# A change to a kernel

A Trainium2 kernel in raw Bass. Each change is traced through the code before it is run; then its result is given, and at the end why.

## The inputs

From the reference program:

~~~python
D_MODEL = 1024
BATCH = 1
SEQ = 512
DEPTH = 2
N_META = 16
S5_WIDTH = 512
S5_GROUP = 16
S5_GROUPS = S5_WIDTH // S5_GROUP
S5_STATE = 64
DT_MIN = 1e-3
DT_MAX = 1e-1
LRU_WIDTH = 512
LRU_HEADS = 8
LRU_HEAD_DIM = LRU_WIDTH // LRU_HEADS
CONV_WIDTH = 4
LRU_C = 8.0
N_BRANCH = 2
D_IN = S5_WIDTH + 2 * LRU_WIDTH + N_BRANCH * D_MODEL
DENSE_FF = 3 * D_MODEL
N_EXPERTS = 8
TOP_K = 2
EXPERT_FF = 3 * D_MODEL // 2
MOE_BLOCK = 256
N_DENSE = (DEPTH + 1) // 2
N_MOE = DEPTH // 2
EPS = 1e-6
kernel_name = "hybrid_s5_rglru_gated_moe_trunk"
~~~

The reference program's inputs, by name, type and shape:

~~~text
x: float32 [1, 512, 1024]
meta_tokens: float32 [16, 1024]
mix_norm: float32 [2, 1024]
w_in: float32 [2, 1024, 3584]
merge_bias: float32 [2, 2048]
s5_lambda_re: float32 [2, 32, 64]
s5_lambda_im: float32 [2, 32, 64]
s5_log_dt: float32 [2, 32]
s5_b_re: float32 [2, 32, 64, 16]
s5_b_im: float32 [2, 32, 64, 16]
s5_c_re: float32 [2, 32, 16, 64]
s5_c_im: float32 [2, 32, 16, 64]
s5_d: float32 [2, 512]
s5_w_glu: float32 [2, 512, 512]
s5_b_glu: float32 [2, 512]
s5_w_proj: float32 [2, 512, 1024]
lru_conv_w: float32 [2, 4, 512]
lru_conv_b: float32 [2, 512]
lru_w_rgate: float32 [2, 8, 64, 64]
lru_b_rgate: float32 [2, 512]
lru_w_igate: float32 [2, 8, 64, 64]
lru_b_igate: float32 [2, 512]
lru_lambda: float32 [2, 512]
lru_w_proj: float32 [2, 512, 1024]
w_out: float32 [2, 1024, 1024]
ffn_norm: float32 [2, 1024]
dense_w_gate: float32 [1, 1024, 3072]
dense_w_up: float32 [1, 1024, 3072]
dense_w_down: float32 [1, 3072, 1024]
router_w: float32 [1, 1024, 8]
router_b: float32 [1, 8]
moe_w_gate: float32 [1, 8, 1024, 1536]
moe_w_up: float32 [1, 8, 1024, 1536]
moe_w_down: float32 [1, 8, 1536, 1024]
final_norm: float32 [1024]
~~~

## The kernel

This version passes the check below. Parts that the changes do not touch are left out, as marked.

~~~python
from contextlib import ExitStack
import concourse.bass as bass
from concourse import mybir
F32 = mybir.dt.float32
F32R = mybir.dt.float32r
ALU = mybir.AluOpType
ACT = mybir.ActivationFunctionType
AX_X = mybir.AxisListType.X
P = 128
D = 1024
DK = D // P
META = 16
T = 512 + META
TH = T // 2
LAYERS = 2
W5 = 512
MT = W5 // P
GROUPS, GC, GS = 32, 16, 64
L = P // GC
NC = T // L
GB = 4
NB = GROUPS // GB
PADW = (2 * L - 1) * GC
TAPS = 400
SP2 = LAYERS * GROUPS
FF = 1536
FT = FF // P
EXPERTS = 8
TR = T - META
TOK = 128
# ... lines 31 to 44 stand in the diff
LRU_C = 8.0
UNIT = 8 * P
RING = 3
HALVES = ((0, slice(0, UNIT // 2)), (1, slice(UNIT // 2, UNIT)))
# ... lines 49 to 52 left out
STEP = 6
UNITS = LAYERS * U_MIX + 2 * U_FF
U_MOE = 3 * FT
RAWS, WIDES = 9, 6
AHEAD = 4
HCOLS = 512
CH = FF // HCOLS
ACC_MIX, ACC_FF = 24, 16
# ... lines 61 to 65 left out
NCOL = _at
def build(nc, xT, W, cols_d, s5p, s5m, wg, rw, rb, fg, out, hs_d, u_d, y_d, xg_d, yg_d):
    ctx = ExitStack()
    with ctx:
# ... lines 70 to 74 left out
        def place(name, shape, dt=F32, at=None):
            n = 4
            for s in shape[1:]:
                n *= s
            if at is None:
                start = region(n)
            else:
                start = at[0]
                at[0] += (n + 31) // 32 * 32
                assert at[0] <= at[1], name
            return nc.alloc_sbuf_tensor_at(name, shape, dt, offset=start)
# ... lines 86 to 88 left out
        def sem(name):
            return ctx.enter_context(nc.semaphore(name))
        H = shared(4 * 2 * DK * T)
        h = H()
        hs = place("hs", [P, DK, T], at=h)
        hn = place("hn", [P, DK, T], at=h)
# ... lines 95 to 138 left out
        LR = shared(4 * (14 * T + T + 3 + 8))
# ... lines 140 to 156 left out
        UU = shared(4 * GROUPS * NC)
# ... lines 158 to 160 left out
        rs = place("rs", [P, T], at=[LR()[0] + 4 * 8 * T, LR()[1]])
        cols = place("cols", [P, NCOL])
# ... lines 163 to 174 left out
        ones = place("ones", [P, P])
        ident = place("ident", [P, PADW])
# ... lines 177 to 193 left out
        xth = place("xth", [P, 2, DK, TOK], F32R, at=f)
        xtl = place("xtl", [P, 2, DK, TOK], F32R, at=f)
# ... lines 196 to 198 left out
        hth = place("hth", [P, 2, FT, TOK], F32R, at=f)
        htl = place("htl", [P, 2, FT, TOK], F32R, at=f)
# ... lines 201 to 205 left out
        mwh = [place(f"mwh{i}", [P, UNIT], F32R, at=f) for i in range(WIDES)]
        mwl = [place(f"mwl{i}", [P, UNIT], F32R, at=f) for i in range(WIDES)]
# ... lines 208 to 218 left out
        ev, oneE, extra, incl, ebase, xtmp, rankE, baseE, capE = (place(n, [P, EXPERTS], at=f) for n in
# ... lines 220 to 224 left out
        tabf = place("tabf", [P, EXTRA + 1 + EXPERTS], at=f)
        sf = place("sf", [P, 2, TB], at=f)
        assert f[0] <= LR()[0] + 4 * 3 * T
        f = [LR()[0] + 4 * 3 * T, LR()[1]]
# ... lines 229 to 234 stand in the diff
        yb = place("yb", [TOK, TB, D], at=f)
        f = [xh_at, xh_at + 4 * 2 * DK * T]
        ot = place("ot", [TOK, 2, D], at=f)
        sqt = place("sqt", [TOK, D], at=f)
        assert cursor[0] <= nc.sbuf_usable_end
        acc = ctx.enter_context(nc.psum_tensor("acc", [P, 2, 2, 512], F32))
        side = ctx.enter_context(nc.psum_tensor("side", [P, 4, 512], F32))
# ... lines 242 to 247 left out
        unit_done = [sem(f"unit_done{i}") for i in range(RING)]
        acc_free = [sem(f"acc_free{i}") for i in range(2)]
# ... lines 250 to 265 stand in the diff
        taps_done, taps_ready, turn_ready = sem("taps_done"), sem("taps_ready"), sem("turn_ready")
        p1_done, p2_done, p3_done = sem("p1_done"), sem("p2_done"), sem("p3_done")
# ... lines 268 to 276 stand in the diff
        zero_set, zeroed, tok_done, hn_tok_ready, hs_tok_ready, scattered, gm_landed = (
            sem(n) for n in ("zero_set", "zeroed", "tok_done", "hn_tok_ready", "hs_tok_ready", "scattered", "gm_landed"))
# ... lines 279 to 281 left out
        wide_done = [sem(f"wide_done{i}") for i in range(WIDES)]
        xt_landed = [sem("xt_landed0"), sem("xt_landed1")]
# ... lines 284 to 289 stand in the diff
        ya_in, sum_ready, rms2_ready, sq2_ready, ot_ready = (
            [sem(f"ya_in{t}") for t in range(TB)], sem("sum_ready"), sem("rms2_ready"), sem("sq2_ready"), sem("ot_ready"))
# ... lines 292 to 295 left out
        def col(name, layer, tile):
            at, n = COLS[name]
            return cols[:, at + layer * n + tile:at + layer * n + tile + 1]
        def use(u, more=0):
            return u % RING, u // RING + more
        def halves(x):
# ... lines 302 to 307 stand in the diff
            return x.rearrange("p j c -> p c j")
        def moe_sums(nt, t):
            return acc[:, t, :, :] if nt == 2 else acc[:, :, 1, :]
# ... lines 311 to 316 left out
        def moe_blocks():
            return [(b, BEFORE[b], NT[r], NT[ORDER[b + 1]] if b + 1 < EXPERTS else 0) for b, r in enumerate(ORDER)]
# ... lines 319 to 324 stand in the diff
        def slot_of(k):
# ... lines 326 to 331 left out
        def _(sp):
            sp.dma_start(cols[:, :], cols_d).then_inc(small_landed, 16)
            for m in range(DK):
                sp.dma_start(hs[:, m, :], xT[:, m, :]).then_inc(x_landed, 16)
# ... lines 336 to 373 left out
        def _(pool):
            g = nc.gpsimd
            chain = [0]
            def link(ins):
                chain[0] += 1
                ins.then_inc(pool_chain, 1)
                pool.wait_ge(pool_chain, chain[0])
            def tt(out, a, b, op):
                link(g.tensor_tensor(out, a, b, op))
# ... lines 383 to 393 left out
            t1, t2 = pp["t1"][:, :], pp["t2"][:, :]
# ... lines 395 to 397 left out
            def product(outr, outi, ar, ai, br, bi, x1=t1, x2=t2):
                tt(x1, ar, br, ALU.mult)
                tt(x2, ai, bi, ALU.mult)
                tt(x1, x1, x2, ALU.subtract)
                tt(x2, ar, bi, ALU.mult)
                tt(outi, ai, br, ALU.mult)
                tt(outi, outi, x2, ALU.add)
                link(g.tensor_copy(outr, x1))
# ... lines 406 to 416 left out
            for k in range(2, L + 1):
                product(apr[:, k, :], api[:, k, :], apr[:, k - 1, :], api[:, k - 1, :], apr[:, 1, :], api[:, 1, :])
            for l in range(LAYERS):
                if l:
                    pool.wait_ge(hs_ready, hs_at_norm[1])
                    link(g.memset(zero[:, :], 0.0))
# ... lines 423 to 429 stand in the diff
                    pool.wait_ge(hs_ready, hs_at_norm[2])
# ... lines 431 to 437 left out
                for b in range(NB):
# ... lines 439 to 461 left out
                    for j in range(L):
                        ab = lambda x: x[:, L - 1 - j, gs].unsqueeze(2).to_broadcast(wide)
                        y1, y2 = (v(x[:, j * 64:j * 64 + 64]) for x in (pt1, pt2))
                        g.tensor_tensor(y1, ab(apr), bx[:, :, :], ALU.mult)
                        last = g.tensor_tensor(y2, ab(api), by[:, :, :], ALU.mult)
# ... lines 467 to 480 left out
                    for i in range(1, 7):
# ... lines 482 to 492 left out
                        last = g.tensor_tensor(sinT[:, :, k:k + n], z2, z4, ALU.add)
                        if i < 6:
                            link(last)
                    last.then_inc(tab_ready, 1)
# ... lines 497 to 503 left out
            g.affine_select(out=tri[:, :, :], in_=tri[:, :, :], compare_op=ALU.is_gt, fill=0.0, base=0,
                            pattern=[[1, EXPERTS], [-1, EXPERTS]], channel_multiplier=0).then_inc(const_ready, 1)
            pool.wait_ge(zeroed, ZDMAS * 16)
            pool.wait_ge(slot_ready, 1)
            for t in range(TB):
                pool.wait_ge(hn_tok_ready, t + 1)
                for k in range(2):
# ... lines 511 to 536 stand in the diff
                    pool.wait_ge(ytok_ready, i + (TILES + 1))
                    pool.sem_inc(pool_turn, 1)
                    pool.dma_start(rows(yg_d, at), ytok[:, 0, :]).then_inc(extra_stored, 16)
                    pool.wait_ge(extra_stored, i * 16 + 16)
                    pool.sem_inc(pool_turn, 1)
            for c in range(2):
                pool.wait_ge(y_stored[c], (TILES + 1 - c) // 2 * 16)
# ... lines 544 to 549 left out
        def _(act):
            a = nc.scalar
            chain = [0]
            def link(ins):
                chain[0] += 1
                ins.then_inc(act_chain, 1)
                act.wait_ge(act_chain, chain[0])
            def split_hi(u, more=0):
# ... lines 558 to 562 left out
                for h, cs in HALVES:
                    act.wait_ge(raw_landed[s][h], n * 16 + 16)
                    a.activation(wh[s][:, cs], raw[s][:, cs], ACT.Copy).then_inc(hi_ready[s], 1)
            def arrived(u, more=0):
                s, n = use(u, more)
                act.wait_ge(unit_done[s], n + 1)
            def square(i, m):
# ... lines 570 to 573 left out
                span = slice(META if i == 3 else 0, T)
                a.activation(hn[:, m, span], hs[:, m, span], ACT.Square).then_inc(sq_ready, 1)
            def norm(i):
# ... lines 577 to 583 stand in the diff
                for m in range(DK):
                    act.wait_ge(hn_ready, i * DK + m + 1)
                    a.activation(xh[:, m, :], hn[:, m, :], ACT.Copy).then_inc(xh_ready, 1)
            def lru_pair(l, q):
# ... lines 588 to 592 left out
                for i in range(2):
                    t = l * MT + 2 * q + i
                    a.activation(th[:, i, :], ra[:, i, :], ACT.Tanh, scale=sp8[:, t:t + 1]).then_inc(lru_t, 1)
                act.wait_ge(lru_t, 2 * n + 2)
                for i in range(2):
                    t = l * MT + 2 * q + i
                    a.activation(ra[:, i, :], ra[:, i, :], ACT.Exp, scale=sp8n[:, t:t + 1]).then_inc(lru_a, 1)
                act.wait_ge(lru_m, n + 1)
                a.activation(th[:, :, :], th[:, :, :], ACT.Sqrt).then_inc(lru_r, 1)
            def lru_out(l, q):
                for t in (2 * q, 2 * q + 1):
                    act.wait_ge(yb_ready, l * MT + t + 1)
                    a.activation(ybh[:, t, AT0[l]:T], gg[:, t, AT0[l]:T], ACT.Copy).then_inc(ybh_ready, 1)
            def gate_sigmoid(l, q):
                t, r = q // 2, q % 2
                act.wait_ge(gm_done, l * 8 + q + 1)
                act.wait_ge(u_out, 64 * (l + 1))
# ... lines 610 to 612 left out
                a.activation(halves(dst[:, t % 2, :]), side[:, 2:4, 0:TH], ACT.Sigmoid,
                             bias=col(("b_r", "b_i")[r], l, t)).then_inc(ri_ready, 1)
# ... lines 615 to 770 left out
            for l in range(LAYERS):
                if l:
                    act.dma_start(hs_d[:, DK - 1:DK, :], hs[:, DK - 1:DK, :]).then_inc(hs_saved, 16)
# ... lines 774 to 785 left out
            for t in range(TB):
                act.wait_ge(tok_done, t + 1)
                a.activation(hs_tok[:, t, :].rearrange("p (b c) -> p b c", b=2),
                             side[0:TOK, 2 - t % 2 * 2:4 - t % 2 * 2, :], ACT.Copy).then_inc(hs_tok_ready, 1)
            act.wait_ge(lg_done, 1)
            a.activation(lgt[0:EXPERTS, :], acc[0:EXPERTS, 0, 0, 0:TR], ACT.Copy).then_inc(lgt_ready, 1)
            for t in range(TB):
# ... lines 793 to 796 left out
                a.activation(hn_tok[:, t, :].rearrange("p (b c) -> p b c", b=2),
                             side[0:TOK, 2 - t % 2 * 2:4 - t % 2 * 2, :], ACT.Copy).then_inc(hn_tok_ready, 1)
            def wide_hi_of(b, j):
                w, n = j % WIDES, b * (U_MOE // WIDES) + j // WIDES
# ... lines 801 to 809 stand in the diff
                    act.wait_ge(wide_done[j % WIDES], b * (U_MOE // WIDES) + (j // WIDES + 1))
                for j in range(U_MOE):
                    if j + AHEAD < U_MOE:
                        wide_hi_of(b, j + AHEAD)
                    elif nxt:
                        wide_hi_of(b + 1, j + AHEAD - U_MOE)
                    if j in SILU_AT:
                        c = SILU_AT.index(j)
                        arrived(j)
# ... lines 819 to 836 stand in the diff
                        arrived(U_MOE - 1)
                    x = 0
                    if slack:
                        x = (tb + t) % 2
                        reach(act, y_stored[x], (tb + t) // 2 * 16)
                    else:
                        act.wait_ge(pool_turn, tb * 3 - (TILES * 3 - 1))
                    a.activation(ytok[:, x, :].rearrange("p (b c) -> p b c", b=2), moe_sums(nt, t), ACT.Copy)\
                        .then_inc(ytok_ready, 1)
# ... lines 846 to 853 left out
            with act.If(n_extra > 0):
                for c in range(2):
                    act.wait_ge(y_stored[c], (TILES + 1 - c) // 2 * 16)
# ... lines 857 to 868 left out
        def _(dve):
            v = nc.vector
            chain = [0]
            def link(ins):
                chain[0] += 1
                ins.then_inc(dve_chain, 1)
                dve.wait_ge(dve_chain, chain[0])
            def tt(out, a, b, op):
                return v.tensor_tensor(out, a, b, op)
            def split_lo(u, more=0):
# ... lines 879 to 881 left out
                for h, cs in HALVES:
                    dve.wait_ge(hi_ready[s], n * 2 + (h + 1))
                    tt(wl[s][:, cs], raw[s][:, cs], wh[s][:, cs].bitcast(F32), ALU.subtract).then_inc(lo_ready[s], 1)
            def arrived(u, more=0):
                s, n = use(u, more)
                dve.wait_ge(unit_done[s], n + 1)
# ... lines 888 to 901 stand in the diff
                if i < 3:
                    lower(DK - 1)
            def conv(l, m):
# ... lines 905 to 910 left out
                for k in range(1, 4):
                    last = v.scalar_tensor_tensor(out=xc[:, m, :], in0=xpad[:, k:k + T], scalar=w(k),
# ... lines 913 to 915 left out
                last.then_inc(xc_ready, 1)
            def lru_pair(l, q):
                n = l * 2 + q
                dve.wait_ge(lru_a, 2 * n + 2)
                dve.wait_ge(xc_ready, l * MT + 2 * q + 2)
# ... lines 921 to 944 left out
            def mixer(l, setup=()):
# ... lines 946 to 948 left out
                for k in range(U_IN):
# ... lines 950 to 952 left out
                    b, part = slot_of(k)
# ... lines 954 to 1150 left out
            for l in range(LAYERS):
                if l:
# ... lines 1153 to 1175 left out
                    tt(v2[k], v2[k], v1[k], ALU.subtract).then_inc(d_ready, 1)
# ... lines 1177 to 1194 left out
            mine = total.unsqueeze(2).to_broadcast(we)
            other = total.unsqueeze(1).to_broadcast(we)
            tt(cmp3[k], other, mine, ALU.is_gt)
            link(tt(cmp4[k], other, mine, ALU.is_equal))
# ... lines 1199 to 1216 stand in the diff
            link(tt(slot[k], pos[k], baseE[k].unsqueeze(1).to_broadcast(w8), ALU.add))
            link(tt(big[k], big[k], xtmp[k].unsqueeze(1).to_broadcast(w8), ALU.mult))
# ... lines 1219 to 1237 left out
            link(v.reciprocal(g1[k], g1[k]))
            link(tt(g2[k], g1[k], ex[k], ALU.mult))
            def wide_lo_of(b, j):
# ... lines 1241 to 1256 stand in the diff
                        for t in range(nt):
# ... lines 1258 to 1274 stand in the diff
            for b, tb, nt, nxt in moe_blocks():
                moe_block(b, tb, nt, nxt)
            dve.wait_ge(tab_ready2, 1)
            n_extra = dve.value_load(tab[0:1, 0:1], min_val=0, max_val=EXTRA)
# ... lines 1279 to 1302 left out
        def _(pe):
            mm = nc.tensor.matmul
# ... lines 1305 to 1307 left out
            def unit(u, jobs, more=0, before=None, sums=None, short=False):
# ... lines 1309 to 1311 left out
                for n, (k, a, hi, lo, first, last) in enumerate(jobs):
# ... lines 1313 to 1316 left out
                    for i, (w, x) in enumerate(parts):
                        for b, (t0, t1) in enumerate(spans):
                            out = acc[:, a, b, 0:t1 - t0] if sums is None else sums[a][:, b, 0:t1 - t0]
                            ins = mm(out, w, x[:, t0:t1],
                                     start=first and i == 0, stop=last and i == 2)
# ... lines 1322 to 1337 stand in the diff
                    pe.wait_ge(lo_ready[s], n * 2 + 2)
                for k in range(DK):
                    pe.wait_ge(xl_ready, split + k + 1)
                    for a, (s, _) in enumerate(slots):
                        w_hi, w_lo = (w[s][:, k * P:(k + 1) * P] for w in (wh, wl))
                        for i, (w, x) in enumerate(((w_hi, xh), (w_hi, xl), (w_lo, xh))):
                            for b in range(2):
                                ins = mm(acc[:, a, b, 0:TH], w, x[:, k, b * TH:(b + 1) * TH],
                                         start=k == 0 and i == 0, stop=k == DK - 1 and i == 2)
                        if k == DK - 1:
                            ins.then_inc(unit_done[s], 1)
            def gate_mm(l, q):
                t, r = q // 2, q % 2
                pe.wait_ge(xc_ready, l * MT + t + 1)
# ... lines 1352 to 1355 left out
                for hd in range(2):
                    rows = slice(hd * 64, hd * 64 + 64)
                    for b in range(2):
                        ins = mm(side[rows, 2 + b, 0:TH], gw[rows, r, t, :], xc[rows, t, b * TH:(b + 1) * TH],
                                 start=True, stop=True)
                ins.then_inc(gm_done, 1)
            def mixer(l):
# ... lines 1363 to 1366 left out
                for k in range(2, U_IN):
# ... lines 1368 to 1370 left out
                    b, part = slot_of(k)
# ... lines 1372 to 1374 left out
                    if part == 0:
# ... lines 1376 to 1383 left out
                        for i in range(GB):
                            ins = mm(side[:, 2, TAPS + i * GC:TAPS + (i + 1) * GC], m1t[:, i, :], c1[:, i, :],
# ... lines 1386 to 1390 left out
                        for j in range(L):
                            at = (L - 1 - j) * GC
                            out4 = side[:, 1, :].rearrange("p (g j h) -> p g j h", g=GB, h=GC)[:, :, j, :]
                            ins = mm(out4, ident[:, at:at + P], taps[:, :].rearrange("p (g h) -> p g h", g=GB),
# ... lines 1395 to 1463 left out
            def down(l, u0, e, e_all, last=False):
                more = e * (U_FF // RING)
                for q in range(FT // 3):
                    tiles = [(2 * q + i, k) for i in range(2) for k in range(FT)]
                    for j in range(3):
# ... lines 1469 to 1471 left out
                        pe.wait_ge(fl_ready, e_all * FT + (8 if q == 0 and j == 0 else FT))
# ... lines 1473 to 1485 left out
            for l in range(LAYERS):
                if l:
# ... lines 1488 to 1490 left out
                    def rows_of(src, t, pair):
                        for m in range(DK):
                            ins = nc.tensor.transpose(side[0:TOK, 2 * pair + m // 4, m % 4 * P:(m % 4 + 1) * P],
                                                      src[:, m, META + t * TOK:META + (t + 1) * TOK], ident[:, 0:P])
                        ins.then_inc(tok_done, 1)
                    for t in range(TB):
                        if t == 1:
                            pe.wait_ge(rms_ready, 4)
# ... lines 1499 to 1504 stand in the diff
                        ins = mm(acc[0:EXPERTS, 0, 0, 0:TR], rws[:, m, :], hn[:, m, META:T], start=m == 0, stop=m == DK - 1)
                    ins.then_inc(lg_done, 1)
                    pe.wait_ge(lgt_ready, 1)
                    for t in range(TB):
                        ins = nc.tensor.transpose(acc[0:TOK, 1, 0, t * EXPERTS:(t + 1) * EXPERTS],
                                                  lgt[0:EXPERTS, t * TOK:(t + 1) * TOK], ident[0:EXPERTS, 0:EXPERTS])
                    ins.then_inc(lgt_done, 1)
                    for t in range(TB):
                        pe.wait_ge(*((hn_tok_ready, t - 1) if t >= 2 else (hs_tok_ready, TB - 1 + t)))
                        if t == 2:
# ... lines 1515 to 1517 left out
                            mm(acc[0:TOK, 1, 1, 0:TB * EXPERTS], ones[0:TOK, 0:TOK], sel, start=True, stop=True)\
                                .then_inc(pos_done, 1)
                        rows_of(hn, t, 1 - t % 2)
                    continue
# ... lines 1522 to 1536 stand in the diff
                for j in range(U_MOE):
                    w = j % WIDES
                    pe.wait_ge(wide_lo[w], b * (U_MOE // WIDES) + (j // WIDES + 1))
                    if j < 2 * 4 * CH:
                        c, up, i = j // 8, j // 4 % 2, j % 4
                        for t in range(nt):
                            if i == 0 and not up:
                                if c == 0:
                                    pe.wait_ge(xtl_ready, tb + (t + 1))
                                    reach(pe, ytok_ready, tb - 1 if t == 0 and prev == 2 else tb)
                                else:
                                    pe.wait_ge(silu_ready, hidden_at(tb, nt, c - 1, t) + 1)
                            if i == 0 and up:
                                if c == 0:
                                    reach(pe, ytok_ready, tb)
                                else:
                                    pe.wait_ge(hidden_ready, hidden_at(tb, nt, c - 1, t) + 1)
# ... lines 1554 to 1560 stand in the diff
                            pe.wait_ge(htl_ready, hidden_at(tb, nt, k // 4, nt - 1) + 1)
                        for t in range(nt):
                            if k == 0 and nt == 2:
# ... lines 1564 to 1570 stand in the diff
                    if j in TURN_AT:
                        c = TURN_AT.index(j)
                        for t in range(nt):
                            n, x = hidden_at(tb, nt, c, t), (hidden_at(tb, nt, c, t) if slack else c) % 2
# ... lines 1575 to 1586 stand in the diff
            pe.wait_ge(tab_ready2, 1)
            prev = 0
            for b, tb, nt, nxt in moe_blocks():
                moe_block(b, tb, nt, nxt, prev)
                prev = nt
            n_extra = pe.value_load(tab[0:1, 0:1], min_val=0, max_val=EXTRA)
            with pe.If(n_extra > 0):
# ... lines 1594 to 1599 stand in the diff
NEXT_AT = (28, 31)
# ... lines 1601 to 1611 left out
def layout(inputs):
# ... lines 1613 to 1616 left out
    tiles = lambda v: np.moveaxis(v.reshape(-1, P, *v.shape[1:]), 0, 1)
    arrays["xT"] = tiles(x.T)
    W = np.empty((UNITS + EXPERTS * U_MOE, P, UNIT), np.float32)
    at = [0]
# ... lines 1621 to 1655 left out
    cols = np.empty((P, NCOL), np.float32)
# ... lines 1657 to 1669 left out
    both = [np.concatenate(p, axis=1) for p in ((br, bi), (bi, br), (cr, ci), (ci, cr))]
# ... lines 1671 to 1692 left out
~~~

## The check

Each version is built for the chip and then run in the instruction-level simulator with its race detector on. The run must end, and the outputs must be finite and agree with the reference within bounds. A version can fail by a data race, a semaphore race, a deadlock, NaN or inf, wrong values, a read of memory that it has not written, or a refusal by the build. The simulator fills memory that was never written with NaN and refuses most reads of bytes that still belong to an earlier tile.

## Change 1, to the kernel above

~~~diff
--- before.py
+++ after.py
@@ -31,14 +31,16 @@
 TB = TR // TOK
 AT0 = (0, META)
 NT = (2, 2, 2, 1, 1, 1, 1, 1)
-CAPS = tuple(n * TOK for n in NT)
+HALF = TOK // 2
+CAPS = (2 * TOK, TOK + HALF, TOK + HALF) + (TOK,) * (EXPERTS - 3)
 BASE = tuple(sum(CAPS[:p]) for p in range(EXPERTS))
 ORDER = (3, 0, 4, 1, 5, 2, 6, 7)
 TILES = sum(NT)
 BEFORE = tuple(sum(NT[r] for r in ORDER[:b]) for b in range(EXPERTS))
 WIDE = sum(n == 2 for n in NT)
-EXTRA = 4
-SLOTS = (TILES + EXTRA) * TOK
+EXTRA = 5
+FIRST_EXTRA = sum(CAPS)
+SLOTS = FIRST_EXTRA + EXTRA * TOK
 ZROWS = 8
 U32 = mybir.dt.uint32
 EPS = 1e-6
@@ -229,6 +231,7 @@
         xt = place("xt", [TOK, 2, D], at=f)
         sg = place("sg", [TOK, 2, HCOLS], at=f)
         hb = place("hb", [TOK, 2, HCOLS], at=f)
+        part = place("part", [HALF, 2, HCOLS], at=[UU()[0], UU()[1]])
         ytok = place("ytok", [TOK, 2, D], at=f)
         f = H()
         ya = place("ya", [TOK, TB, D], at=f)
@@ -250,16 +253,16 @@
         x_landed, small_landed = sem("x_landed"), sem("small_landed")
         const_ready = sem("const_ready")
         hs_ready, sq_ready, ss_ready, rms_ready = sem("hs_ready"), sem("sq_ready"), sem("ss_ready"), sem("rms_ready")
+        inv_ready, spread_ready = sem("inv_ready"), sem("spread_ready")
         hn_ready, xh_ready, xl_ready = sem("hn_ready"), sem("xh_ready"), sem("xl_ready")
         hs_saved, hs_back = sem("hs_saved"), sem("hs_back")
         prep_in = sem("prep_in")
         prep_act, prep_dve, prep_pool = sem("prep_act"), sem("prep_dve"), sem("prep_pool")
-        up_ready, u_out, u_in = sem("up_ready"), sem("u_out"), sem("u_in")
-        xp_ready, xc_ready, gg_ready = sem("xp_ready"), sem("xc_ready"), sem("gg_ready")
+        u_out, u_in = sem("u_out"), sem("u_in")
+        xc_ready = sem("xc_ready")
         gm_done, ri_ready = sem("gm_done"), sem("ri_ready")
         lru_a, lru_t, lru_m, lru_r = sem("lru_a"), sem("lru_t"), sem("lru_m"), sem("lru_r")
         yb_ready, ybh_ready, ybl_ready = sem("yb_ready"), sem("ybh_ready"), sem("ybl_ready")
-        gates_ready = sem("gates_ready")
         pb_landed = [sem("pb_landed0"), sem("pb_landed1")]
         wg_landed = sem("wg_landed")
         m1t_ready, tab_ready, c_ready = sem("m1t_ready"), sem("tab_ready"), sem("c_ready")
@@ -268,9 +271,9 @@
         m_act, m_dve, m2_ready, rot_ready = sem("m_act"), sem("m_dve"), sem("m2_ready"), sem("rot_ready")
         ys_ready, y_out, y_in = sem("ys_ready"), [sem("y_out0"), sem("y_out1")], [sem("y_in0"), sem("y_in1")]
         y1_ready, y1h_ready, y1l_ready = sem("y1_ready"), sem("y1h_ready"), sem("y1l_ready")
-        sg_ready, y2_ready, y2h_ready, y2l_ready = sem("sg_ready"), sem("y2_ready"), sem("y2h_ready"), sem("y2l_ready")
+        y2_ready, y2h_ready, y2l_ready = sem("y2_ready"), sem("y2h_ready"), sem("y2l_ready")
         mg_ready = sem("mg_ready")
-        g_ready, f_ready, fh_ready, fl_ready = sem("g_ready"), sem("f_ready"), sem("fh_ready"), sem("fl_ready")
+        f_ready, fh_ready, fl_ready = sem("f_ready"), sem("fh_ready"), sem("fl_ready")
         lgt_ready, lgt_done = sem("lgt_ready"), sem("lgt_done")
         lg_done, ex_ready, d_ready, mask_ready, pos_done, slot_ready, tab_ready2 = (
             sem(n) for n in ("lg_done", "ex_ready", "d_ready", "mask_ready", "pos_done", "slot_ready", "table_ready"))
@@ -284,6 +287,7 @@
         xt_turned, xth_ready, xtl_ready = (sem(n) for n in ("xt_turned", "xth_ready", "xtl_ready"))
         silu_ready, hidden_ready, hidden_turned, hth_ready, htl_ready = (
             sem(n) for n in ("silu_ready", "hidden_ready", "hidden_turned", "hth_ready", "htl_ready"))
+        upper_ready, part_ready = sem("upper_ready"), sem("part_ready")
         y_first, ytok_ready, extra_stored = sem("y_first"), sem("ytok_ready"), sem("extra_stored")
         pool_turn = sem("pool_turn")
         y_stored = [sem("y_stored0"), sem("y_stored1")]
@@ -302,6 +306,13 @@
             return x.rearrange("p (b c) -> p b c", b=2)
         def live(l, x):
             return x[:, META:T] if l else halves(x)
+        def span_of(i):
+            return META if i == 3 else 0
+        def quarter(i):
+            return (T - span_of(i)) // 4
+        def spread(i):
+            w = 2 * quarter(i)
+            return acc[:, 0, 1, 0:2 * w].rearrange("p (b c) -> p b c", b=2) if i == 3 else side[:, 2:4, 0:w]
         def summed(l, pair):
             return pair[:, 0, 0:TR] if l else pair[:, :, 0:TH]
         def perm(x):
@@ -319,6 +330,8 @@
         def reach(eng, which, n):
             if not isinstance(n, int) or n > 0:
                 eng.wait_ge(which, n)
+        def rows_in(b, t):
+            return min(TOK, CAPS[ORDER[b]] - t * TOK) if isinstance(b, int) and b < EXPERTS else TOK
         def hidden_at(tb, nt, c, t):
             return tb * 3 + (c * nt + t)
         hs_at_norm = [0, 8, 24, 32, 96]
@@ -423,7 +436,7 @@
                     for z in range(0, SLOTS, P):
                         n = min(P, SLOTS - z)
                         pool.dma_start(xg_d[z:z + n, :], zero[0:n, :]).then_inc(zeroed, 16)
-                    for z in range(TILES * TOK, SLOTS, P):
+                    for z in range(FIRST_EXTRA, SLOTS, P):
                         n = min(P, SLOTS - z)
                         pool.dma_start(yg_d[z:z + n, :], zero[0:n, :]).then_inc(zeroed, 16)
                     pool.wait_ge(zeroed, ZDMAS * 16)
@@ -511,26 +524,28 @@
                     pool.indirect_dma_start(xg_d, bass.IndirectOffsetOnAxis(ap=idx[0:TOK, k, t:t + 1], axis=0),
                                             hn_tok[:, t, :], None).then_inc(scattered, 16)
             pool.wait_ge(scattered, 2 * TB * 16)
-            def rows(d, at):
-                return d[at:at + TOK, :] if isinstance(at, int) else d[bass.ds(at, TOK), :]
+            def rows(d, at, n=TOK):
+                return d[at:at + n, :] if isinstance(at, int) else d[bass.ds(at, n), :]
             def load(b, tb, nt, at):
                 if b:
                     pool.wait_ge(xt_turned, tb)
                 for t in range(nt):
-                    pool.dma_start(xt[:, t, :], rows(xg_d, at + t * TOK)).then_inc(xt_landed[t], 16)
+                    n = rows_in(b, t)
+                    pool.dma_start(xt[0:n, t, :], rows(xg_d, at + t * TOK, n)).then_inc(xt_landed[t], 16)
             load(0, 0, NT[ORDER[0]], BASE[ORDER[0]])
             for b, tb, nt, nxt in moe_blocks():
                 if nxt:
                     load(b + 1, tb + nt, nxt, BASE[ORDER[b + 1]])
                 for t in range(nt):
                     pool.wait_ge(ytok_ready, tb + t + 1)
-                    pool.dma_start(rows(yg_d, BASE[ORDER[b]] + t * TOK), ytok[:, (tb + t) % 2, :])\
+                    n = rows_in(b, t)
+                    pool.dma_start(rows(yg_d, BASE[ORDER[b]] + t * TOK, n), ytok[0:n, (tb + t) % 2, :])\
                         .then_inc(y_stored[(tb + t) % 2], 16)
             pool.wait_ge(tab_ready2, 1)
             n_extra = pool.value_load(tab[0:1, 0:1], min_val=0, max_val=EXTRA)
             with pool.If(n_extra > 0):
                 with pool.Fori(0, n_extra) as i:
-                    at = i * TOK + TILES * TOK
+                    at = i * TOK + FIRST_EXTRA
                     pool.wait_ge(xt_turned, i + TILES)
                     pool.sem_inc(pool_turn, 1)
                     pool.dma_start(xt[:, 0, :], rows(xg_d, at)).then_inc(xt_landed[0], 16)
@@ -577,7 +592,8 @@
                 act.wait_ge(const_ready, 1)
                 a.activation(warm[:, :], ones[:, 0:1], ACT.Sqrt)
                 act.wait_ge(ss_ready, i + 1)
-                a.activation(live(i == 3, rs[:, :]), summed(i == 3, side[:, 0:2, :]), ACT.Sqrt, scale=1.0 / D, bias=EPS)\
+                w = quarter(i)
+                a.activation(rs[:, 0:w], side[:, 0, 0:w], ACT.Sqrt, scale=1.0 / D, bias=EPS)\
                     .then_inc(rms_ready, 1)
                 if i == 3:
                     return
@@ -801,9 +817,10 @@
                 act.wait_ge(unit_landed[j % RAWS], (b * (U_MOE // RAWS) + (j // RAWS + 1)) * 16)
                 reach(act, wide_done[w], n)
                 a.activation(mwh[w][:, :], mraw[j % RAWS][:, :], ACT.Copy).then_inc(wide_hi[w], 1)
-            def gather_hi(n, t):
+            def gather_hi(n, t, r=TOK):
                 act.wait_ge(xt_turned, n + 1)
-                a.activation(xth[:, t, :, :].rearrange("p (b k) s -> p b (k s)", b=2), side[:, 0:2, :], ACT.Copy)\
+                a.activation(xth[:, t, :, 0:r].rearrange("p (b k) s -> p b k s", b=2),
+                             side[:, 0:2, :].rearrange("p b (k s) -> p b k s", k=4)[:, :, :, 0:r], ACT.Copy)\
                     .then_inc(xth_ready, 1)
             def moe_block(b, tb, nt, nxt, slack=1):
                 def arrived(j):
@@ -819,18 +836,35 @@
                         for t in range(nt):
                             n, x = hidden_at(tb, nt, c, t), (hidden_at(tb, nt, c, t) if slack else c) % 2
                             reach(act, hidden_ready, n - slack)
-                            a.activation(sg[:, x, :], acc[:, 0, t, :], ACT.Silu).then_inc(silu_ready, 1)
+                            r = rows_in(b, t)
+                            if r == HALF:
+                                a.activation(part[:, 0, :], acc[HALF:TOK, 0, 1, :], ACT.Copy).then_inc(upper_ready, 1)
+                                act.wait_ge(part_ready, halves_before(b) * CH + c + 1)
+                            a.activation(sg[0:r, x, :], part[:, 0, :] if r == HALF else acc[:, 0, t, :], ACT.Silu)\
+                                .then_inc(silu_ready, 1)
+                    if j in MUL_AT and rows_in(b, nt - 1) == HALF:
+                        arrived(j)
+                        a.activation(part[:, 1, :], acc[HALF:TOK, 1, 1, :], ACT.Copy).then_inc(upper_ready, 1)
                     if j in TURN_AT:
                         c = TURN_AT.index(j)
                         for t in range(nt):
                             n, x = hidden_at(tb, nt, c, t), (hidden_at(tb, nt, c, t) if slack else c) % 2
                             act.wait_ge(hidden_turned, n + 1)
-                            a.activation(hth[:, t, 4 * c:4 * c + 4, :].rearrange("p k s -> p (k s)"), side[:, 2 + x, :],
+                            r = rows_in(b, t)
+                            a.activation(hth[:, t, 4 * c:4 * c + 4, 0:r],
+                                         side[:, 2 + x, :].rearrange("p (k s) -> p k s", k=4)[:, :, 0:r],
                                          ACT.Copy).then_inc(hth_ready, 1)
                     if j in NEXT_AT and NEXT_AT.index(j) < nxt:
                         t = NEXT_AT.index(j)
-                        gather_hi(tb + nt + t, t)
+                        gather_hi(tb + nt + t, t, rows_in(b + 1, t))
                 for t in range(nt):
+                    if rows_in(b, t) == HALF:
+                        x = (tb + t) % 2
+                        arrived(U_MOE - 1)
+                        reach(act, y_stored[x], (tb + t) // 2 * 16)
+                        a.activation(ytok[0:HALF, x, :].rearrange("p (b c) -> p b c", b=2), moe_sums(nt, t)[HALF:TOK],
+                                     ACT.Copy).then_inc(upper_ready, 1)
+                        continue
                     if t == 0 and nt == 2:
                         act.wait_ge(y_first, 1 + sum(NT[r] == 2 for r in ORDER[:b]))
                     else:
@@ -888,14 +922,15 @@
             def norm(i):
                 name, layer = (("mix_norm", 0), ("ffn_norm", 0), ("mix_norm", 1), ("ffn_norm", 1))[i]
                 dve.wait_ge(rms_ready, i + 1)
-                span = slice(META if i == 3 else 0, T)
-                link(v.reciprocal(rs[:, span], rs[:, span]))
+                span, w = slice(span_of(i), T), quarter(i)
+                v.reciprocal(rs[:, 0:w], rs[:, 0:w]).then_inc(inv_ready, 1)
+                dve.wait_ge(spread_ready, i + 1)
                 def lower(m):
                     dve.wait_ge(xh_ready, xh_at_norm(i) + m + 1)
                     tt(xl[:, m, :], hn[:, m, :], xh[:, m, :].bitcast(F32), ALU.subtract).then_inc(xl_ready, 1)
                 for m in range(DK):
                     g = col(name, layer, m)
-                    v.scalar_tensor_tensor(out=hn[:, m, span], in0=hs[:, m, span], scalar=g, in1=rs[:, span],
+                    v.scalar_tensor_tensor(out=halves(hn[:, m, span]), in0=halves(hs[:, m, span]), scalar=g, in1=spread(i),
                                            op0=ALU.mult, op1=ALU.mult).then_inc(hn_ready, 1)
                     if m and i < 3:
                         lower(m - 1)
@@ -1199,18 +1234,24 @@
             link(tt(cmp4[k], cmp4[k], tri[k], ALU.mult))
             link(tt(cmp3[k], cmp3[k], cmp4[k], ALU.add))
             link(v.reduce_sum(rankE[k], cmp3[k], AX_X))
-            v.tensor_scalar(baseE[k], rankE[k], float(WIDE), float(TOK), ALU.min, ALU.mult)
-            link(v.tensor_scalar(capE[k], rankE[k], float(WIDE), float(TOK), ALU.is_lt, ALU.mult))
+            v.tensor_scalar(baseE[k], rankE[k], 3.0, float(HALF), ALU.min, ALU.mult)
+            v.tensor_scalar(xtmp[k], rankE[k], 1.0, float(HALF), ALU.min, ALU.mult)
+            v.tensor_scalar(capE[k], rankE[k], 3.0, float(HALF), ALU.is_lt, ALU.mult)
+            link(v.tensor_scalar(extra[k], rankE[k], 1.0, float(HALF), ALU.is_lt, ALU.mult))
+            tt(baseE[k], baseE[k], xtmp[k], ALU.add)
+            link(tt(capE[k], capE[k], extra[k], ALU.add))
             link(v.scalar_tensor_tensor(out=baseE[k], in0=rankE[k], scalar=float(TOK), in1=baseE[k],
                                         op0=ALU.mult, op1=ALU.add))
             link(v.tensor_scalar(capE[k], capE[k], float(TOK), 0.0, ALU.add, ALU.add))
             link(tt(xtmp[k], total, capE[k], ALU.subtract))
             v.tensor_scalar(extra[k], xtmp[k], 0.0, 0.0, ALU.is_gt, ALU.add)
             link(v.tensor_scalar(ebase[k], xtmp[k], float(TOK), 0.0, ALU.is_gt, ALU.add))
+            v.tensor_scalar(incl[k], xtmp[k], float(2 * TOK), 0.0, ALU.is_gt, ALU.add)
             link(tt(extra[k], extra[k], ebase[k], ALU.add))
+            link(tt(extra[k], extra[k], incl[k], ALU.add))
             link(v.tensor_tensor_scan(incl[k], oneE[k], extra[k], 0.0, ALU.mult, ALU.add))
             link(tt(ebase[k], incl[k], extra[k], ALU.subtract))
-            link(v.tensor_scalar(xtmp[k], ebase[k], float(TOK), float(TILES * TOK), ALU.mult, ALU.add))
+            link(v.tensor_scalar(xtmp[k], ebase[k], float(TOK), float(FIRST_EXTRA), ALU.mult, ALU.add))
             link(tt(xtmp[k], xtmp[k], capE[k], ALU.subtract))
             link(tt(xtmp[k], xtmp[k], baseE[k], ALU.subtract))
             tt(big[k], pos[k], capE[k].unsqueeze(1).to_broadcast(w8), ALU.is_ge)
@@ -1241,16 +1282,21 @@
                 w = j % WIDES
                 dve.wait_ge(wide_hi[w], b * (U_MOE // WIDES) + (j // WIDES + 1))
                 tt(mwl[w][:, :], mraw[j % RAWS][:, :], mwh[w][:, :].bitcast(F32), ALU.subtract).then_inc(wide_lo[w], 1)
-            def gather_lo(n, t):
+            def gather_lo(n, t, r=TOK):
                 dve.wait_ge(xth_ready, n + 1)
-                as2 = lambda x: x[:, t, :, :].rearrange("p (b k) s -> p b (k s)", b=2)
-                tt(as2(xtl), side[:, 0:2, :], as2(xth).bitcast(F32), ALU.subtract).then_inc(xtl_ready, 1)
+                as2 = lambda x: x.rearrange("p (b k) s -> p b k s", b=2)
+                low = xtl[:, t, :, :] if r == TOK else xth[:, t, :, HALF:TOK]
+                tt(as2(low), side[:, 0:2, :].rearrange("p b (k s) -> p b k s", k=4)[:, :, :, 0:r],
+                   as2(xth[:, t, :, 0:r].bitcast(F32)), ALU.subtract).then_inc(xtl_ready, 1)
             def moe_block(b, tb, nt, nxt, slack=1):
                 for j in range(U_MOE):
                     if j + AHEAD < U_MOE:
                         wide_lo_of(b, j + AHEAD)
                     elif nxt:
                         wide_lo_of(b + 1, j + AHEAD - U_MOE)
+                    if j in SILU_AT and rows_in(b, nt - 1) == HALF:
+                        dve.wait_ge(upper_ready, halves_before(b) * (2 * CH + 1) + SILU_AT.index(j) * 2 + 1)
+                        tt(part[:, 0, :], part[:, 0, :], acc[0:HALF, 0, 1, :], ALU.add).then_inc(part_ready, 1)
                     if j in MUL_AT:
                         c = MUL_AT.index(j)
                         dve.wait_ge(wide_done[j % WIDES], b * (U_MOE // WIDES) + (j // WIDES + 1))
@@ -1258,17 +1304,30 @@
                             n, x = hidden_at(tb, nt, c, t), (hidden_at(tb, nt, c, t) if slack else c) % 2
                             dve.wait_ge(silu_ready, n + 1)
                             reach(dve, hidden_turned, n - slack)
-                            tt(hb[:, x, :], sg[:, x, :], acc[:, 1, t, :], ALU.mult).then_inc(hidden_ready, 1)
+                            r = rows_in(b, t)
+                            if r == HALF:
+                                dve.wait_ge(upper_ready, halves_before(b) * (2 * CH + 1) + c * 2 + 2)
+                                link(tt(part[:, 1, :], part[:, 1, :], acc[0:HALF, 1, 1, :], ALU.add))
+                            tt(hb[0:r, x, :], sg[0:r, x, :], part[:, 1, :] if r == HALF else acc[:, 1, t, :], ALU.mult)\
+                                .then_inc(hidden_ready, 1)
                     if j in TURN_AT:
                         c = TURN_AT.index(j)
                         for t in range(nt):
                             n, x = hidden_at(tb, nt, c, t), (hidden_at(tb, nt, c, t) if slack else c) % 2
                             dve.wait_ge(hth_ready, n + 1)
-                            flat = lambda y: y[:, t, 4 * c:4 * c + 4, :].rearrange("p k s -> p (k s)")
-                            tt(flat(htl), side[:, 2 + x, :], flat(hth).bitcast(F32), ALU.subtract).then_inc(htl_ready, 1)
+                            r, ks = rows_in(b, t), slice(4 * c, 4 * c + 4)
+                            tt(htl[:, t, ks, :] if r == TOK else hth[:, t, ks, HALF:TOK],
+                               side[:, 2 + x, :].rearrange("p (k s) -> p k s", k=4)[:, :, 0:r],
+                               hth[:, t, ks, 0:r].bitcast(F32), ALU.subtract).then_inc(htl_ready, 1)
                     if j in NEXT_AT and NEXT_AT.index(j) < nxt:
                         t = NEXT_AT.index(j)
-                        gather_lo(tb + nt + t, t)
+                        gather_lo(tb + nt + t, t, rows_in(b + 1, t))
+                if rows_in(b, nt - 1) == HALF:
+                    x = (tb + 1) % 2
+                    dve.wait_ge(ytok_ready, tb + 1)
+                    dve.wait_ge(upper_ready, (halves_before(b) + 1) * (2 * CH + 1))
+                    y2 = ytok[0:HALF, x, :].rearrange("p (b c) -> p b c", b=2)
+                    tt(y2, y2, moe_sums(nt, 1)[0:HALF], ALU.add).then_inc(ytok_ready, 1)
             for j in range(AHEAD):
                 wide_lo_of(0, j)
             gather_lo(0, 0)
@@ -1322,16 +1381,29 @@
                 ins.then_inc(unit_done[s], 1)
             def add_squares(i, m):
                 pe.wait_ge(sq_ready, i * DK + m + 1)
-                for b, (t0, t1) in enumerate(((META, T),) if i == 3 else ((0, TH), (TH, T))):
-                    ins = mm(side[:, b, 0:t1 - t0], ones[:, :], hn[:, m, t0:t1],
+                w = quarter(i)
+                for g in range(4):
+                    t0 = span_of(i) + g * w
+                    ins = mm(side[32 * g:32 * g + 32, 0, 0:w], ones[:, 0:32], hn[:, m, t0:t0 + w],
                              start=m == 0, stop=m == DK - 1)
                 if m == DK - 1:
                     ins.then_inc(ss_ready, 1)
             def norm(i):
                 if i == 0:
-                    pe.wait_ge(const_ready, 1)
+                    pe.wait_ge(const_ready, 2)
                     for m in range(DK):
                         add_squares(i, m)
+                if i == 3:
+                    return
+                spread_inverse(i)
+            def spread_inverse(i):
+                w = quarter(i)
+                pe.wait_ge(inv_ready, i + 1)
+                for g in range(4):
+                    rows = slice(32 * g, 32 * g + 32)
+                    ins = mm(spread(i)[:, g // 2, g % 2 * w:(g % 2 + 1) * w],
+                             ident[rows, 32 * g:32 * g + 1].to_broadcast([32, P]), rs[rows, 0:w], start=True, stop=True)
+                ins.then_inc(spread_ready, 1)
             def first_units(u, split):
                 slots = [use(u + a) for a in range(2)]
                 for s, n in slots:
@@ -1499,6 +1571,8 @@
                         if t >= 2:
                             pe.wait_ge(hs_tok_ready, t - 1)
                         rows_of(hs, t, 1 - t % 2)
+                        if t == 0:
+                            spread_inverse(3)
                     pe.wait_ge(prep_pool, 16 * 2)
                     for m in range(DK):
                         pe.wait_ge(hn_ready, 3 * DK + m + 1)
@@ -1522,15 +1596,20 @@
                 for e in range(2):
                     expert(l, ff_u, e, e)
                     down(l, ff_u, e, e, e == 1)
-            def turn_rows(n, t, uses):
+            def turn_rows(n, t, uses, r=TOK):
                 pe.wait_ge(xt_landed[t], uses * 16)
                 reach(pe, xtl_ready, n)
                 for m in range(DK):
-                    ins = nc.tensor.transpose(side[:, m // 4, m % 4 * P:(m % 4 + 1) * P], xt[:, t, m * P:(m + 1) * P],
-                                              ident[:, 0:P])
+                    ins = nc.tensor.transpose(side[:, m // 4, m % 4 * P:m % 4 * P + r], xt[0:r, t, m * P:(m + 1) * P],
+                                              ident[0:r, 0:r])
                 ins.then_inc(xt_turned, 1)
             def moe_block(b, tb, nt, nxt, prev, slack=1):
-                def product(out, w, cols, hi, lo, first, last):
+                def product(out, w, cols, hi, lo, r, first, last):
+                    if r == HALF:
+                        if first:
+                            mm(out, hi, mwh[w][:, cols], start=True, stop=False)
+                        ins = mm(out[0:HALF], hi[:, 0:HALF], mwl[w][:, cols], start=False, stop=False)
+                        return ins if first else mm(out, hi, mwh[w][:, cols], start=False, stop=last)
                     mm(out, hi, mwh[w][:, cols], start=first, stop=False)
                     mm(out, lo, mwh[w][:, cols], start=False, stop=False)
                     return mm(out, hi, mwl[w][:, cols], start=False, stop=last)
@@ -1554,7 +1633,7 @@
                             for kk in range(2):
                                 k = 2 * i + kk
                                 ins = product(acc[:, up, t, :], w, slice(kk * HCOLS, (kk + 1) * HCOLS),
-                                              xth[:, t, k, :], xtl[:, t, k, :], k == 0, k == DK - 1)
+                                              xth[:, t, k, :], xtl[:, t, k, :], rows_in(b, t), k == 0, k == DK - 1)
                     else:
                         k = j - 8 * CH
                         if k % 4 == 0:
@@ -1564,7 +1643,7 @@
                                 pe.wait_ge(*((silu_ready if t == 0 else hidden_ready), hidden_at(tb, nt, CH - 1, 1) + 1))
                             for h in range(2):
                                 ins = product(moe_sums(nt, t)[:, h, :], w, slice(h * HCOLS, (h + 1) * HCOLS),
-                                              hth[:, t, k, :], htl[:, t, k, :], k == 0, k == FT - 1)
+                                              hth[:, t, k, :], htl[:, t, k, :], rows_in(b, t), k == 0, k == FT - 1)
                             if k == FT - 1 and t == 0 and nt == 2:
                                 ins.then_inc(y_first, 1)
                     ins.then_inc(wide_done[w], 1)
@@ -1575,12 +1654,14 @@
                             pe.wait_ge(hidden_ready, n + 1)
                             reach(pe, htl_ready, n - slack)
                             for q in range(4):
-                                ins = nc.tensor.transpose(side[:, 2 + x, q * P:(q + 1) * P], hb[:, x, q * P:(q + 1) * P],
-                                                          ident[:, 0:P])
+                                r = rows_in(b, t)
+                                ins = nc.tensor.transpose(side[:, 2 + x, q * P:q * P + r], hb[0:r, x, q * P:(q + 1) * P],
+                                                          ident[0:r, 0:r])
                             ins.then_inc(hidden_turned, 1)
                     if j in NEXT_AT and NEXT_AT.index(j) < nxt:
                         t = NEXT_AT.index(j)
-                        turn_rows(tb + nt + t, t, sum(NT[r] > t for r in ORDER[:b + 2]))
+                        turn_rows(tb + nt + t, t, sum(NT[r] > t for r in ORDER[:b + 2]),
+                                  rows_in(b + 1, t))
             pe.wait_ge(hn_tok_ready, TB)
             pe.wait_ge(hs_tok_ready, TB)
             turn_rows(0, 0, 1)
@@ -1594,6 +1675,8 @@
                 with pe.Fori(0, n_extra) as i:
                     turn_rows(i + TILES, 0, i + (EXPERTS + 1))
                     moe_block(i + EXPERTS, i + TILES, 1, 0, 1, slack=0)
+def halves_before(b):
+    return sum(CAPS[r] % TOK != 0 for r in ORDER[:b])
 SILU_AT = (3, 11, 19)
 MUL_AT = (7, 15, 23)
 TURN_AT = (9, 17, 26)
~~~

### Trace

1. Hunks in order.
- Constants: `CAPS` (256,192,192,128×5), `EXTRA` 5, `FIRST_EXTRA`, `SLOTS`.
- Placement: `part` in the UU region.
- Semaphores: six unused-looking names go; `inv_ready`, `spread_ready`, `upper_ready`, `part_ready` come.
- Helpers: `span_of`, `quarter`, `spread`, `rows_in`.
- Pool: zero loop over yg_d, partial-row loads and stores.
- ACT: narrow sqrt, 64-column gathers, `part` copies, split ytok copy.
- DVE: norm through PSUM, rank/capacity arithmetic, `part` adds, ytok add.
- PE: four column-tile sums, `spread_inverse`, 64-row transposes, two-matmul product.

2. Slots. sum(CAPS) = 256+384+640 = 1280; `SLOTS` = 1280+640 = 1920, and before (11+4)*128 = 1920, so the DRAM shapes stay. Zero DMAs: 15 for xg_d, then 1280..1920 gives 5 for yg_d. `ZDMAS` is in left-out lines, so whether it counts 20 cannot be read.

3. DVE arithmetic. baseE = 128r + 64·min(r,3) + 64·min(r,1): r=0→0, 1→256, 2→448, 3→640, 4→768, equal to `BASE`. capE = 128 + 64[r<3] + 64[r<1]: 256,192,192,128. Overflow: an expert gets at most 512 tokens, so rank 1 spills 320, three tiles, which the new `incl` term (`float(2 * TOK)`) counts. Two experts at 512 give 2+3 = 5 = `EXTRA`. Each reader comes after a `link` that follows its writer: `xtmp` is written before `link(...extra...)` and read after; `incl` is read one link later, then rewritten by the scan.

4. Norm sums. w = 132 for i<3, 128 for i=3. Each g writes `side[32 * g:32 * g + 32, 0, 0:w]`, one quadrant, with start at m==0. Do the four starts wipe each other? The Trainium skill's PSUM page clears bits per bank × written quadrant, so the four accumulation groups are independent. Sqrt reads all 128 partitions of columns 0:w, all written.

5. Spread. `ident[rows, 32*g:32*g+1]` has its 1 in row 32g, since `ident[:, 0:P]` serves as the identity, so every output partition gets rs[32g, n]. For i<3, bank 2 takes g=0,1 and bank 3 takes g=2,3 at columns 0 and 132; DVE reads [P,2,264], matching `halves(hn[:, m, span])`. For i=3, acc(0,1) holds 4×128 columns read as [P,2,256]. One PSUM input per DVE instruction. DVE waits `spread_ready`, PE waits `inv_ready`, ACT gave `rms_ready`: a chain, no cycle.

6. Can g=0 and g=1 collide? They use row tiles 0 and 32 and both write all quadrants of one bank with nothing between them. The skill's PSUM page says such row-tile writes can overlap and raise the collision error on the chip. On one queue, program order is all there is. That is a true hardware hazard; whether the simulator's detector follows PE against PE is not shown. It stays open as the main risk.

7. `pe.wait_ge(const_ready, 2)`. The visible increment is the one on `tri`, late on Pool. Whether the second increment is `ident`'s lies in left-out lines. Likewise PE's calls to norm(1) and norm(2) are not printed; the `if i == 0` in the body suggests it is called for others.

8. Norm 3 banks. hs rows for t=0 go to side banks 2,3; spread goes to acc(0,1), logits to acc(0,0), later acc(1,0) and acc(1,1). DVE's reads of acc(0,1) meet no other writer. rs sits at LR+16896; xt covers LR+6336..14528, so the early xt load misses it; sg and hb are written only after PE's later products.

9. `part`: 2*512*4 = 4096 bytes in 4*32*66 = 8448. MoE buffers end at LR+3T, and xt, sg, hb, ytok take 24576 of 25388 bytes in LR, so UU is not covered by the printed lists.

10. Half tiles: ranks 1 and 2 are b=3 and b=5; `halves_before` gives 0 and 1. t=0 has 128 rows, t=1 has min(128,64)=64. Load, transpose `xt[0:64]` with `ident[0:64,0:64]`, output 64 columns per 128; readers take `[..., 0:r]`. No unwritten columns are read.

11. ACT fills xth 0:64, DVE fills 64:128 with the low part after `xth_ready`; PE waits `xtl_ready`. The stationary operand hi|lo gives rows 0:64 = hi·wh and 64:128 = lo·wh; `out[0:HALF]` adds hi·wl. The first matmul starts the full bank, so every bit is set; the last closes it full. Their sum equals the old three terms. hth follows the same lines.

12. `upper_ready` per half block: silu/mul for c=0,1,2 make 1..6, ytok makes 7 = 2*CH+1. DVE waits 1,2,3,4,5,6,7 for b=3 and 8..14 for b=5. At j=3 ACT issues wide_hi 7, silu for t=0, copies acc[64:128,0,1], then waits `part_ready`; DVE has done wide_lo 7 by then, so it arrives. `part_ready` values: 1..3, then 4..6. At j=11 ACT needs hidden_ready from j=7, which DVE did first. No cycle.

13. Overwriting `part`: ACT's copy at c=1 follows arrived(11), and PE at j=8 waited for silu c=0; the up half at j=12 waited `hidden_ready` c=0. ACT and DVE reads of bank (0,1) or (1,1) are separated by `upper_ready`; PE re-enters those banks only after silu or hidden counts. `link` guards the add into part[:,1] before its multiply.

14. ytok: does a second incrementing engine race on `ytok_ready`? DVE waits tb+1 (ACT's first tile) before making tb+2. ACT's next increment needs PE's next block, whose up half does `reach(pe, ytok_ready, tb)` with the new tb, i.e. DVE's count. Pool's waits are each met by one ordered increment. ACT waited `y_stored[x]` before writing, DVE follows through `upper_ready`.

15. Operand rules. The tiles rearranged in `gather_hi` and `gather_lo` have three free dimensions. ACT shifts partitions 64..127 to 0..63, both quadrant starts. In the extra loop b is not an int, so `rows_in` gives 128. Partial stores cover all 1280 regular rows of yg_d.

16. Weighing: no printed line yields a certain fault. Riskiest is the pair of row-tile matmuls in `spread_inverse`, only possibly reported; next come the unseen `ZDMAS` and `const_ready`. The riskiest new semaphore use, `ytok_ready` from two engines, is closed by `dve.wait_ge(ytok_ready, tb + 1)` and PE's reach. The forecast is a pass, with a bank conflict as the likeliest alternative.

Verdict before the run: it passes the check (chance of passing: 66 in 100).

### Result

The version failed with a data race.

~~~text
PsumBankConflict: PSUM bank conflict (core 0): PE WRITE(side) and the earlier PE WRITE(side) both use PSUM bank 6, partitions 0-31, and nothing orders them: the earlier instruction is PE instruction #33 and engine PE is only synchronized with PE instructions through #32. PSUM collision: two Tensor Engine matmuls from different row tiles (stationary operands at SBUF partitions 0 and 32, tiling mode 32x128) write the same PSUM bank quadrant (partitions 0-127 and 0-127) without ordering. The PE array runs different row tiles of one tiling mode concurrently; on trn2 this is NRT error 1004 (PSUM_COLLISION) at 4 or more fp32 columns per matmul and silently wrong sums at 1-2 columns.
Prior Instruction I-10876 :  PE Matmult wait:S[inv_ready]>=1 out=[dt.float32@side_set+1024:[[2048, 128], [1, 132]]] in=[dt.float32@rs_125_set:[[528, 32], [1, 132]], dt.float32@ident_143_set:[[240, 32], [0, 128]]] start_tensor_calc=True stop_tensor_calc=True tile_size=(32, 128) tile_position=(0, 0) 
Current Instruction I-10877 :  PE Matmult out=[dt.float32@side_set+1156:[[2048, 128], [1, 132]]] in=[dt.float32@rs_125_set+16896:[[528, 32], [1, 132]], dt.float32@ident_143_set+7712:[[240, 32], [0, 128]]] start_tensor_calc=True stop_tensor_calc=True tile_size=(32, 128) tile_position=(32, 0) 
~~~

## Trying a fix

Step 6 found it: in `spread_inverse`, g=0 (I-10876, `tile_position=(0, 0)`) and g=1 (I-10877, `tile_position=(32, 0)`) both write bank 6 of `side`, with queue order alone. Contracting all 128 partitions removes the row tiles, and it leaves the outputs the same, because each chosen `ident` column is zero outside row 32g.

~~~diff
--- before.py
+++ after.py
@@ -1401,7 +1401,6 @@
                 pe.wait_ge(inv_ready, i + 1)
                 for g in range(4):
-                    rows = slice(32 * g, 32 * g + 32)
                     ins = mm(spread(i)[:, g // 2, g % 2 * w:(g % 2 + 1) * w],
-                             ident[rows, 32 * g:32 * g + 1].to_broadcast([32, P]), rs[rows, 0:w], start=True, stop=True)
+                             ident[:, 32 * g:32 * g + 1].to_broadcast([P, P]), rs[:, 0:w], start=True, stop=True)
                 ins.then_inc(spread_ready, 1)
             def first_units(u, split):
~~~

All four matmuls now use the full array, so no two row tiles meet in one bank, also for `spread(3)`. `rs[:, 0:w]` is finite and written on all partitions, so the zero rows add nothing. No count or space changes. The message's instruction #33 shows that the 32 square sums and the wait on `const_ready` for 2 were passed. The unseen `ZDMAS` and the half-tile path, not yet reached, remain the risks. Chance of passing: 66 in 100.

The patched version passed the check.

The run confirms that full contraction removes the `PsumBankConflict` and that the outputs still agree; the patched version was not run on a chip. The patch cures the fault and gives up only the 32-row operands. No other printed place needs mending. That `ident` is zero outside row 32g rests on left-out lines, though the passing outputs bear it out.

## Why change 1 failed

The deciding rule is in the Trainium skill's PSUM page: matmuls from different row tiles must not write one bank and quadrant at the same time, and software has to order them. Before the change the norm had no such writes: the sums took `ones[:, :]` over all partitions and `Sqrt` filled `rs` directly, with no spread. A chip would be harmed too: the page gives measured error 1004 at four or more fp32 columns, and `w` is 132.

The trace in hindsight. Step 6 had the fault and its rule, then left it open: "whether the simulator's detector follows PE against PE is not shown". The check lists races, and `spread_inverse` has only one wait, before its loop. On every schedule, nothing but queue order stands between the two writes. "On one queue, program order is all there is" should have closed it as a failure, since the page that step cites leaves synchronization between row tiles to software, and the code adds none.

Step 16 is false where it says "no printed line yields a certain fault" and where it calls the pair "only possibly reported". Its own ranking put this pair first and still forecast a pass.

A contrast was printed. `gate_mm` also uses two row tiles, but writes `side[rows, 2 + b, 0:TH]`, so each row tile lands in other quadrants. The four sums in step 4 use the full contraction with separate output quadrants.

The unseen `ZDMAS` and `const_ready` increments were left as doubts. The patched version leaves both alone and passes, so neither fails this check.

To carry over. When a change slices a matmul's contraction operands at partitions 32g, check whether matmuls of different row tiles write the same PSUM bank and quadrant with no wait that orders them. Within one tiling mode, disjoint columns and program order on PE do not make that safe.
